# A change to a kernel

A Trainium2 kernel in raw Bass. Each change is traced through the code before it is run; then its result is given, and at the end why.

## The inputs

From the reference program:

~~~python
D_MODEL = 2048
BATCH = 1
SEQ = 256
DEPTH = 1
DEC_BATCH = 8
DEC_SEQ = 1
PAST_LEN = 2048
PAGE_SIZE = 128
HEAD_DIM = 128
N_HEADS = D_MODEL // HEAD_DIM
H_SB = N_HEADS // 2
H_FOX = N_HEADS - H_SB
D_SB = H_SB * HEAD_DIM
D_FOX = H_FOX * HEAD_DIM
D_IN = 3 * D_SB + 3 * D_FOX + H_FOX
SCALE = HEAD_DIM ** -0.5
Q_BLOCK = 128
N_GROUPS = 4
EXPERTS_PER_GROUP = 8
N_EXPERTS = N_GROUPS * EXPERTS_PER_GROUP
D_EXPERT = D_MODEL // 8
TOP_K_EXPERT = 2
RMS_EPS = 1e-6
kernel_name = "hymba_style_stickbreak_fox_hmoe_step"
_drawn_inputs = setup_inputs
def setup_inputs(seed: int = 0) -> dict:
    key = jax.random.key(seed)
    ks = jax.random.split(key, 24)
    n_pages = PAST_LEN // PAGE_SIZE
    n_used = DEC_BATCH * n_pages
    n_phys = n_used + max(1, n_used // 4)
    nrm = lambda k, shape, s=1.0: jax.random.normal(k, shape, jnp.float32) * s
    ds = D_MODEL ** -0.5
    page_table = jax.random.permutation(ks[0], n_phys)[:n_used].astype(jnp.int32).reshape(DEC_BATCH, n_pages)
    return {
        "x_prompt": nrm(ks[1], (BATCH, SEQ, D_MODEL)),
        "x_sample": nrm(ks[2], (DEC_BATCH, DEC_SEQ, D_MODEL)),
        "cache_sb_k": nrm(ks[3], (DEPTH, n_phys, PAGE_SIZE, H_SB, HEAD_DIM)),
        "cache_sb_v": nrm(ks[4], (DEPTH, n_phys, PAGE_SIZE, H_SB, HEAD_DIM)),
        "cache_fox_k": nrm(ks[5], (DEPTH, n_phys, PAGE_SIZE, H_FOX, HEAD_DIM)),
        "cache_fox_v": nrm(ks[6], (DEPTH, n_phys, PAGE_SIZE, H_FOX, HEAD_DIM)),
        "cache_fox_logf": jax.nn.log_sigmoid(3.0 + nrm(ks[7], (DEPTH, n_phys, PAGE_SIZE, H_FOX), 0.5)),
        "page_table": page_table,
        "norm_attn_g": 1.0 + nrm(ks[8], (DEPTH, D_MODEL), 0.02),
        "w_in": nrm(ks[9], (DEPTH, D_MODEL, D_IN), ds),
        "b_forget": 3.0 + nrm(ks[10], (DEPTH, H_FOX), 0.5),
        "g_sb_out": 1.0 + nrm(ks[11], (DEPTH, D_SB), 0.02),
        "g_fox_out": 1.0 + nrm(ks[12], (DEPTH, D_FOX), 0.02),
        "w_out": nrm(ks[13], (DEPTH, D_MODEL, D_MODEL), ds),
        "norm_ffn_g": 1.0 + nrm(ks[14], (DEPTH, D_MODEL), 0.02),
        "w_router_group": nrm(ks[15], (DEPTH, D_MODEL, N_GROUPS), ds),
        "b_router_group": nrm(ks[16], (DEPTH, N_GROUPS), 0.01),
        "w_router_expert": nrm(ks[17], (DEPTH, N_GROUPS, D_MODEL, EXPERTS_PER_GROUP), ds),
        "b_router_expert": nrm(ks[18], (DEPTH, N_GROUPS, EXPERTS_PER_GROUP), 0.01),
        "w_expert_gate": nrm(ks[19], (DEPTH, N_EXPERTS, D_MODEL, D_EXPERT), ds),
        "w_expert_up": nrm(ks[20], (DEPTH, N_EXPERTS, D_MODEL, D_EXPERT), ds),
        "w_expert_down": nrm(ks[21], (DEPTH, N_EXPERTS, D_EXPERT, D_MODEL), D_EXPERT ** -0.5),
        "norm_final_g": 1.0 + nrm(ks[22], (D_MODEL,), 0.02),
    }
def setup_inputs(seed=0):
    import zlib
    import numpy as np
    out = dict(_drawn_inputs(seed))
    spreads = {}
    factors = {'g_sb_out': 4.413,
     'b_router_group': 48.017,
     'norm_final_g': 7.909,
     'g_fox_out': 7.379,
     'norm_ffn_g': 3.379,
     'b_router_expert': 8.0}
    for name, (base, spread) in spreads.items():
        noise = np.random.default_rng([zlib.crc32(name.encode()), seed]).standard_normal(out[name].shape)
        drawn = base * np.exp(spread * noise) if base else spread * noise
        out[name] = __import__('jax').numpy.asarray(drawn.astype(out[name].dtype))
    for name, factor in factors.items():
        out[name] = (out[name] * factor).astype(out[name].dtype)
    return out
~~~

## The kernel

This version passes the check below. Parts that the changes do not touch are left out, as marked.

~~~python
import math
from contextlib import ExitStack
import concourse.bass as bass
from concourse import mybir
F32 = mybir.dt.float32
I32 = mybir.dt.int32
ALU = mybir.AluOpType
ACT = mybir.ActivationFunctionType
AX = mybir.AxisListType.X
P = 128
D = 2048
SEQ = 256
NB = 8
T = SEQ + NB
HD = 128
H = 8
KC = D // P
PAGES = 16
SCALE = HD ** -0.5
EPS = 1e-6
NG = 4
EPG = 8
NE = NG * EPG
FE = D // 8
SLOTS = 64
EXTRA = 10
BLOCKS = NE + EXTRA
CAP = SLOTS - NB
PAIRS = BLOCKS // 2
NEG = -1.0e30
TILES = [(0, P), (P, P), (SEQ, NB)]
# ... lines 32 to 37 left out
class Steps:
    def __init__(self, eng, sem):
        self.eng, self.sem, self.base, self.n = eng, sem, 0, 0
    def step(self, ins):
        self.n += 1
        ins.then_inc(self.sem, 1)
        self.eng.wait_ge(self.sem, self.base + self.n)
    def enter(self, i, first, per_turn):
        self.start = self.base + self.n
        self.base, self.n, self.per_turn = self.start - first * per_turn + i * per_turn, 0, per_turn
    def leave(self, turns):
        assert self.n == self.per_turn, f"steps in a turn: {self.n}, not {self.per_turn}"
        self.base, self.n = self.start + turns * self.per_turn, 0
def wait_past(eng, sem, value):
    if not isinstance(value, int) or value > 0:
        eng.wait_ge(sem, value)
# ... lines 54 to 81 left out
        mm = pe.matmul(banks[i][:, :], lastq[:, n:n + 1].to_broadcast([P, P]), qpart[:, i * 512:(i + 1) * 512],
                       start=True, stop=True)
    mm.then_inc(S["bcast"], 1)
def copy_queries(nc, act, S, banks, qb, n):
    act.wait_ge(S["bcast"], n + 1)
    wait_past(act, S["kused"], PAGES * n)
    for i in range(4):
        nc.scalar.activation(qb[:, i * 512:(i + 1) * 512], banks[i][:, :], ACT.Copy).then_inc(S["qb"], 1)
FIRST = [2, 2, 2, 2, 6, 6]
def load_expert(eng, a, ws, W, s, e):
    k = s
    if k % 3 == 2:
        dst = ws[:, s, :].rearrange("p (j d) -> p j d", j=2)
        src = a["w_expert_down"][0].rearrange("e (j p) d -> e p j d", p=P)[bass.ds(e, 1)].rearrange("a p j d -> (a p) j d")
    else:
        dst = ws[:, s, :]
        w = a["w_expert_gate" if k % 3 == 0 else "w_expert_up"][0].rearrange("e (p c) f -> e p (c f)", p=P)
        src = w[bass.ds(e, 1)].rearrange("a p f -> (a p) f")
    eng.dma_start(dst, src).then_inc(W[s], 16)
def load_out(eng, a, ws, W, j, s):
    w_out = a["w_out"][0].rearrange("(c p) n -> p c n", p=P)
    eng.dma_start(ws[:, s, :].rearrange("p (c n) -> p c n", n=256),
                  w_out[:, :, j * 256:(j + 1) * 256]).then_inc(W[s], 16)
def hybrid_step(nc, a, outs, u_rows, y_rows):
    (y_prompt, y_sample, sbk_p, sbv_p, fxk_p, fxv_p, logf_p, sbk_s, sbv_s, fxk_s, fxv_s, logf_s) = outs
    ctx = ExitStack()
    with ctx:
        def sem(name):
            return nc.alloc_semaphore(name=name)
        def sb(name, shape, dt=F32, where=ctx):
            return where.enter_context(nc.sbuf_tensor(name, shape, dt))
        bank = [ctx.enter_context(nc.psum_tensor(f"bank{i}", [P, 512], F32)) for i in range(8)]
        ident = sb("ident", [P, P])
# ... lines 115 to 121 left out
        lastq = sb("lastq", [P, NB + 1])
        seg = sb("seg", [P, H, PAGES + 1])
        gcol = sb("gcol", [P, 48])
        G_ATTN, G_FFN, G_GRP = 0, 16, 32
        xT = sb("xT", [P, KC, T])
        xn = sb("xn", [P, KC, T])
        qo = sb("qo", [P, 2 * H, T])
        lf = sb("lf", [P, 3, H])
        wr = sb("wr", [P, KC, 64])
        br = sb("br", [P, NG + NE])
        xg = sb("xg", [P, D])
        xgT = sb("xgT", [P, KC, P])
        idx = sb("idx", [P, PAIRS], I32)
        dest = sb("dest", [P, BLOCKS], I32)
        gates = sb("gates", [P, 3, 2])
        extra = sb("extra", [1, 2, EXTRA], I32)
        many = sb("many", [1, BLOCKS], I32)
        many2 = sb("many2", [1, PAIRS], I32)
        iota = sb("iota", [P, P])
# ... lines 141 to 146 left out
        ws = sb("ws", [P, 6, KC * 256])
        W = [sem(f"w_slot{i}") for i in range(6)]
        s_const = sem("s_const")
# ... lines 150 to 158 left out
        S = {n: sem("b_" + n) for n in B_SEMS.split()}
        E = {n: sem("d_" + n) for n in "xg xgp xgT".split()}
# ... lines 161 to 182 left out
        A = {n: sem("a_" + n) for n in (
# ... lines 184 to 186 left out
        with nc.Block() as block:
            @block.sync
            def _(sp):
                for t, (lo, n) in enumerate(TILES):
                    src = a["x_prompt"][0, lo:lo + n] if t < 2 else a["x_sample"].rearrange("b s d -> (b s) d")
                    sp.dma_start(xrow[0:n, t, :], src).then_inc(A[f"x{t}"], 16)
                for i, (name, r0, r1) in enumerate((("norm_attn_g", 0, 16), ("norm_ffn_g", 16, 32),
                                                    ("g_sb_out", 32, 40), ("g_fox_out", 40, 48))):
                    sp.dma_start(grow[r0:r1, :], a[name][0].rearrange("(c p) -> c p", p=P)).then_inc(A["g_in"], 16)
                for n in range(8):
                    if n >= 4:
                        sp.wait_ge(A["q_done"], 2 * (n - 4) + 2)
                    c0 = (n // 4) * 3 * H * HD + (n % 4) * 256
                    sp.dma_start(wq[:, n % 4, :, :], w_in[:, :, c0:c0 + 256]).then_inc(A[f"w{n % 4}"], 16)
                sp.wait_ge(A["tpose"], KC)
                sp.wait_ge(A["pt_in"], 16)
                for p in range(LEAD):
                    load_key_page(sp, S, kring, key_caches, ptr, p, n_phys)
                sp.wait_ge(A["lf"], 1)
                sp.dma_start(logf_p[0, 0].rearrange("(t p) h -> p t h", p=P), lf[:, 0:2, :]).then_inc(A["lst"], 16)
                sp.dma_start(logf_s[0].rearrange("b s h -> (b s) h"), lf[0:NB, 2, :]).then_inc(A["lst"], 16)
                sp.wait_ge(A["lst"], 32)
            @block.gpsimd
            def _(pool):
                own = Steps(pool, A["pool"])
                own.step(pool.memset(ones[:, :], 1.0))
                own.step(pool.memset(neg_sb[:, :], 0.0))
                def select(out, src, op, base, pattern, mult, fill):
                    own.step(pool.affine_select(out=out, in_=src, compare_op=op, fill=fill, base=base,
                                                pattern=pattern, channel_multiplier=mult))
                select(ident[:, :], ones[:, :], ALU.is_equal, 0, [[-1, P]], 1, 0.0)
                select(tri_ge[:, :], ones[:, :], ALU.is_ge, 0, [[-1, P]], 1, 0.0)
                select(tri_gt[:, :], ones[:, :], ALU.is_ge, -1, [[-1, P]], 1, 0.0)
                select(tri_le[:, :], ones[:, :], ALU.is_ge, 0, [[1, P]], -1, 0.0)
                select(tri_lt[:, :], ones[:, :], ALU.is_ge, -1, [[1, P]], -1, 0.0)
                select(neg_fx[:, :], neg_sb[:, :], ALU.is_ge, 0, [[-1, P]], 1, NEG)
                select(neg_sb[:, :], neg_sb[:, :], ALU.is_ge, -1, [[1, P]], -1, NEG)
                lv = later[:, :].rearrange("p (b j) -> p b j", j=PAGES)
                ov = ones[:, :].rearrange("p (b j) -> p b j", j=PAGES)
                select(lv, ov, ALU.is_ge, -1, [[PAGES, NB], [1, PAGES]], -1, 0.0)
                select(lv, lv, ALU.is_ge, 0, [[-PAGES, NB], [0, PAGES]], 1, 0.0)
                select(pick[:, :, :].rearrange("p i (g f) -> p i g f", g=2),
                       ones[:, 0:16].rearrange("p (i g f) -> p i g f", g=2, f=2), ALU.is_equal, 0,
                       [[-1, 4], [-64, 2], [-36, 2]], 1, 0.0)
                select(lastq4[:, :, :], ones[:, 0:32].rearrange("p (a h) -> p a h", h=NB), ALU.is_equal, -24,
                       [[-32, 4], [-1, NB]], 1, 0.0)
                own.step(pool.memset(lastq[:, :], 0.0))
                own.step(pool.memset(seg[:, :, :], 1.0))
                own.step(pool.memset(seg[:, :, 0:1], 0.0))
                own.step(pool.memset(fl[:, :], 0.0))
                own.step(pool.memset(lf[:, :, :], 0.0))
                own.step(pool.memset(wr[:, :, NG + NE:64], 0.0))
                pool.memset(ltot[:, :], 0.0).then_inc(s_const, 1)
                pool.wait_ge(A["ptc_in"], 16)
                pool.indirect_dma_start(
                    lfr[:, :], None, a["cache_fox_logf"][0].rearrange("n p h -> n (p h)"),
                    bass.IndirectOffsetOnAxis(ap=ptc[:, 0:1], axis=0)).then_inc(A["lfg"], 16)
            @block.scalar
            def _(act):
# ... lines 246 to 250 left out
                for i in range(4):
                    act.wait_ge(A["tcopy"], 4 * i + 4)
                    nc.scalar.activation(qo[:, 4 * i:4 * i + 4, :].rearrange("p c t -> p (c t)"),
                                         xT[:, 4 * i:4 * i + 4, :].rearrange("p c t -> p (c t)"), ACT.Square).then_inc(A["sq"], 1)
                act.wait_ge(A["ms"], 1)
                nc.scalar.activation(rst[:, :], rst[:, :], ACT.Sqrt).then_inc(A["sqrt"], 1)
                def heads(n):
                    for m in range(2):
                        h = 2 * n + m
                        act.wait_ge(A["q_done"], h + 1)
                        nc.scalar.activation(qo[:, h, :], bank[4 + h % 4][:, 0:T], ACT.Copy).then_inc(A["q_evac"], 1)
                def partial(i):
                    act.wait_ge(A["qp"], 2 * i + 2)
                    nc.scalar.activation(qpart[:, i * 512:(i + 1) * 512], bank[i][:, :], ACT.Copy).then_inc(A["qpc"], 1)
                heads(0)
                partial(0)
                act.dma_start(wr[:, :, 0:NG], a["w_router_group"][0].rearrange("(c p) g -> p c g", p=P)).then_inc(A["wr_in"], 16)
# ... lines 268 to 270 left out
                act.dma_start(br[:, 0:NG], a["b_router_group"].to_broadcast([P, NG])).then_inc(A["wr_in"], 16)
# ... lines 272 to 290 left out
            def _(pe):
# ... lines 292 to 301 left out
                pe.transpose(bank[4][:, 0:48], grow[:, :], ident[0:48, 0:48]).then_inc(A["gt"], 1)
                for c in range(KC):
                    if c % 4 == 0:
                        pe.wait_ge(A["sq"], c // 4 + 1)
# ... lines 306 to 322 left out
                pe.wait_ge(A["xn"], KC)
# ... lines 324 to 368 left out
            def _(dve):
                own = Steps(dve, A["dve"])
                for c in range(KC):
                    dve.wait_ge(A["tpose"], c + 1)
                    dve.tensor_copy(xT[:, c, :], bank[c % 4][:, 0:T]).then_inc(A["tcopy"], 1)
# ... lines 374 to 378 left out
                dve.tensor_scalar(rst[:, :], bank[5][:, 0:T], 1.0 / D, EPS, ALU.mult, ALU.add).then_inc(A["ms"], 1)
                dve.wait_ge(A["sqrt"], 1)
                own.step(dve.reciprocal(rstd[:, :], rst[:, :]))
                for c in range(KC):
                    dve.scalar_tensor_tensor(out=xn[:, c, :], in0=xT[:, c, :], scalar=gcol[:, G_ATTN + c:G_ATTN + c + 1],
                                             in1=rstd[:, :], op0=ALU.mult, op1=ALU.mult).then_inc(A["xn"], 1)
# ... lines 385 to 388 left out
                dve.tensor_copy(fpart[:, :], bank[0][:, 0:T]).then_inc(A["fpc"], 1)
# ... lines 390 to 415 left out
        done_with(nc, A)
        C = {n: sem("c_" + n) for n in C_SEMS.split()}
        attention_and_route(nc, a, ident, ones, tri_ge, tri_lt, neg_sb, neg_fx, pick, lastq, seg, gcol, xT, xn, qo, lf, qpart,
                            cTs, FB, ptr, ws, W, kring, qb, Z, key_caches, w_in, bank, S, C, E, wr, br, xg, xgT, idx, dest,
                            gates, extra, many, many2, iota, destc, drow, xs_pc, g_pc, sqs, srs, outs, u_rows)
# ... lines 421 to 427 stand in the diff
PHASES = 8
UNITS = 2 * PHASES
CH, R, ZB, CB, OB = 1, 4, 5, 6, 7
GSUM = PHASES + 4 * UNITS + 1
OUT = GSUM + 3
# ... lines 433 to 476 left out
def attention_and_route(nc, a, ident, ones, tri_ge, tri_lt, neg_sb, neg_fx, pick, lastq, seg, gcol, xT, xn, qo, lf, qpart,
                        cTs, FB, ptr, ws, W, kring, qb, Z, key_caches, w_in, bank, S, C, E, wr, br, xg, xgT, idx, dest,
                        gates, extra, many, many2, iota, destc, drow, xs_pc, g_pc, sqs, srs, outs, u_rows):
    (_, _, sbk_p, sbv_p, fxk_p, fxv_p, _, sbk_s, sbv_s, fxk_s, fxv_s, _) = outs
    ctx = ExitStack()
    with ctx:
        def sb(name, shape, dt=F32):
            return ctx.enter_context(nc.sbuf_tensor(name, shape, dt))
# ... lines 485 to 515 left out
        eid, rank, full, first, pre, in_blk, odd, blkn, small = (take(2, 2) for i in range(9))
# ... lines 517 to 545 left out
        fin = [sb(f"fin{i}", [P, H * NB]) for i in range(6)]
# ... lines 547 to 563 left out
        block = bstack.enter_context(nc.Block())
        @block.sync
        def _(sp):
            def value_page(s):
                u = s % 4
                if s >= 4:
                    sp.wait_ge(S["vused"], s - 3)
                page = sp.value_load(ptr[0:1, s:s + 1], min_val=0, max_val=n_phys - 1)
                for k in range(2):
                    sp.dma_start(vring[:, u, k, :],
                                 value_caches[k][bass.ds(page, 1)].rearrange("a p f -> (a p) f")).then_inc(S[f"v{u}"], 16)
            for s in range(STEPS):
                value_page(s)
                if s + LEAD < STEPS:
                    load_key_page(sp, S, kring, key_caches, ptr, s + LEAD, n_phys)
            sp.wait_ge(S["kused"], STEPS)
            for j in range(2):
                load_out(sp, a, ws, W, j, j)
            sp.wait_ge(S["vused"], STEPS)
            for j in range(2, 4):
                load_out(sp, a, ws, W, j, j)
            for j in range(4, 6):
                sp.wait_ge(C["sd"], j - 3)
                load_out(sp, a, ws, W, j, j)
            for k in range(6):
                sp.wait_ge(C["sd"], k + 3)
                load_expert(sp, a, ws, W, k, k // 3)
        @block.gpsimd
        def _(pool):
# ... lines 593 to 595 left out
            pool.memset(gates[:, :, :], 0.0).then_inc(S["pad"], 1)
# ... lines 597 to 621 left out
            pool.memset(r2[:, :, :], 0.0).then_inc(C["iota"], 1)
            pool.wait_ge(S["bcast"], NB)
            own.step(pool.memset(xg[:, :], 0.0))
            pool.wait_ge(C["idx"], 1)
            pool.wait_ge(C["rst"], 32)
            for n in range(2):
                wait_past(pool, E["xgp"], 4 * n)
                pool.indirect_dma_start(xg[:, :], None, u_rows[0:SEQ, :],
                                        bass.IndirectOffsetOnAxis(ap=idx[:, n:n + 1], axis=0),
                                        bounds_check=SEQ - 1, oob_is_err=False).then_inc(E["xg"], 16)
        @block.tensor
        def _(pe):
# ... lines 634 to 660 left out
            def rows(src):
# ... lines 662 to 664 left out
            def prompt_head(u, piece, g, h):
                key, val = key_of(u), vT[u % 2]
                if piece == 0:
# ... lines 668 to 672 left out
                    if g == 0:
                        pe.matmul(z[:, 0:SEQ], key[:, 0:P], qo[:, h, 0:SEQ], start=True, stop=True)
                        pe.matmul(z[:, SEQ:384], key[:, P:SEQ], qo[:, h, P:SEQ], start=True, stop=True).then_inc(S["sbz"], 1)
# ... lines 676 to 705 left out
            def sample_max(n):
                pe.wait_ge(S["mx"], n + 1)
                pe.transpose(bank[CH][0:H, 0:P], mxp[:, :], ident[:, :]).then_inc(S["mxT"], 1)
# ... lines 709 to 731 left out
            def square_sums(o):
                pe.wait_ge(C["sq2"], o + 1)
# ... lines 734 to 736 left out
            def out_rows(o):
                j, m = divmod(o, 2)
                if m == 0:
                    pe.wait_ge(W[4 + j % 2], 16 * (j // 2) + 16)
# ... lines 741 to 758 left out
            def token_rows(i):
                t, k = divmod(i, 4)
                pe.wait_ge(S["qb"], 4 * NB)
                if i >= 2:
                    pe.wait_ge(C["rcopy"], i - 1)
                for c in range(4):
                    mm = pe.transpose(bank[4 + i % 2][:, c * P:(c + 1) * P], xn[:, 4 * k + c, t * P:(t + 1) * P], ident[:, :])
                mm.then_inc(C["rt"], 1)
# ... lines 767 to 781 left out
            def bases():
                pe.wait_ge(C["ex"], 1)
                pe.matmul(bank[3][:, P:P + NE], ext[0:NE, :], tri_lt[0:NE, 0:NE], start=True, stop=True)
                pe.matmul(bank[3][:, P + NE:P + 2 * NE], ext[0:NE, :], ident[0:NE, 0:NE], start=True, stop=True).then_inc(C["pe2"], 1)
# ... lines 786 to 795 left out
            def first_tokens():
                pe.wait_ge(E["xg"], 16)
# ... lines 798 to 805 left out
            def sample_out():
# ... lines 807 to 809 left out
                pe.wait_ge(E["xgT"], 4)
                pe.wait_ge(C["son"], 1)
                for i, j in enumerate((6, 7, 0, 1, 2, 3, 4, 5)):
                    s = j if j < 6 else j - 2
                    if j < 6:
                        pe.wait_ge(W[s], 16 if s < 4 else 80)
# ... lines 816 to 891 left out
        def _(act):
# ... lines 893 to 902 left out
            def projected(s):
# ... lines 904 to 906 left out
                dst = (kT[0] if i == 0 else kT[1 + phi % 2]) if i < 2 else vT[i - 2]
                last = 2 * (phi - 2) + 1 if i == 1 else 2 * (phi - 1) + i % 2
# ... lines 909 to 957 left out
            def group_squares(g):
                wait_past(act, S["oc"], UNITS)
                nc.scalar.activation(xn[:, g * H:(g + 1) * H, 0:SEQ], qo[:, g * H:(g + 1) * H, 0:SEQ], ACT.Square).then_inc(C["gsq"], 1)
            def residual_square(o):
                act.wait_ge(C["h"], o + 1)
                nc.scalar.activation(xn[:, o, 0:SEQ], xT[:, o, 0:SEQ], ACT.Square).then_inc(C["sq2"], 1)
                if o % 2 and o // 2 + 2 < 8:
                    load_out(act, a, ws, W, o // 2 + 2, 4 + o // 2 % 2)
            def token_rows(i):
                t, k = divmod(i, 4)
                act.wait_ge(C["rt"], i + 1)
                h0 = 8 * t + 2 * k
                nc.scalar.activation(qo[:, h0:h0 + 2, 0:SEQ], bank[4 + i % 2][:, :].rearrange("p (a f) -> p a f", a=2),
                                     ACT.Copy).then_inc(C["rcopy"], 1)
                if k == 3:
                    act.wait_ge(C["rcopy"], i + 1)
                    act.dma_start(u_rows[t * P:(t + 1) * P, :].rearrange("p (a f) -> p a f", f=SEQ),
                                  qo[:, 8 * t:8 * t + 8, 0:SEQ]).then_inc(C["rst"], 16)
            def first_tokens():
                for k in range(4):
                    act.wait_ge(E["xgp"], k + 1)
                    nc.scalar.activation(xgT[:, 4 * k:4 * k + 4, :].rearrange("p c (b s) -> p c b s", b=2)[:, :, :, NB:SLOTS],
                                         bank[4 + k][:, :].rearrange("p (c b s) -> p c b s", c=4, b=2)[:, :, :, NB:SLOTS],
                                         ACT.Copy).then_inc(E["xgT"], 1)
            def sample_out():
                part = xn[:, :, :].rearrange("p c t -> p (c t)")
                act.wait_ge(C["sms"], 1)
                nc.scalar.activation(srs[:, :], srs[:, :], ACT.Sqrt).then_inc(C["ssqrt"], 1)
                for i, q in enumerate((3, 0, 1, 2)):
                    act.wait_ge(C["sd"], 2 * i + 2)
                    nc.scalar.activation(part[:, q * 512:(q + 1) * 512], bank[4 + q][:, :], ACT.Copy).then_inc(C["part"], 1)
                act.wait_ge(C["sms2"], 1)
                nc.scalar.activation(srs[:, 0:NB], srs[:, 0:NB], ACT.Sqrt).then_inc(C["ssqrt2"], 1)
# ... lines 991 to 994 left out
            act.wait_ge(S["pad"], 1)
            sample_weights(0)
            for s in range(STEPS):
# ... lines 998 to 1024 left out
                if s == GSUM + 2:
                    act.wait_ge(C["gms"], 2)
                    nc.scalar.activation(rst[:, :, :], rst[:, :, :], ACT.Sqrt).then_inc(C["gsqrt"], 1)
                if OUT < s <= OUT + KC:
                    residual_square(s - OUT - 1)
                if s == ROUTE - 2:
                    act.wait_ge(C["ms2"], 1)
                    nc.scalar.activation(rst[:, 0, :], rst[:, 0, :], ACT.Sqrt).then_inc(C["sqrt2"], 1)
# ... lines 1033 to 1044 left out
        def _(dve):
# ... lines 1046 to 1058 left out
            def sample_logs(n):
# ... lines 1060 to 1065 left out
                dve.tensor_scalar(diag[:, :], ident[0:H, 0:H], m8[:, 0:1], None, ALU.mult).then_inc(S["diag"], 1)
# ... lines 1067 to 1090 left out
            def prompt_head(u, piece, g, h):
# ... lines 1092 to 1097 left out
                if piece == 0:
# ... lines 1099 to 1107 left out
                    if g:
                        dve.tensor_tensor(QK[:, h, :], qo[:, H + h, SEQ:T], key_of(u)[:, SEQ:T], ALU.mult).then_inc(S["own_kv"], 1)
                        dve.wait_ge(S["evac"], 4 * (u // 2) + u % 2 + 3)
                        dve.tensor_copy(VN[:, h, :], vT[u % 2][:, SEQ:T]).then_inc(S["own_kv"], 1)
# ... lines 1112 to 1144 left out
            def residual(o):
                dve.wait_ge(C["od"], o + 1)
                dve.tensor_tensor(xT[:, o, 0:SEQ], xT[:, o, 0:SEQ], bank[2 + o % 2][:, 0:SEQ], ALU.add).then_inc(C["h"], 1)
# ... lines 1148 to 1150 left out
            def choose():
                dve.wait_ge(C["lgp"], 1)
                dve.wait_ge(C["iota"], 1)
# ... lines 1154 to 1224 left out
            def write_slots():
                dve.wait_ge(C["idxp"], 1)
                own.step(dve.tensor_scalar(dest[:, :], bank[7][:, PAIRS:PAIRS + BLOCKS], -1.0, drow[:, 0:1], ALU.mult, ALU.add))
                dve.tensor_scalar(idx[:, :], bank[7][:, 0:PAIRS], -1.0, float(T), ALU.mult, ALU.add).then_inc(C["idx"], 1)
            def sample_out():
# ... lines 1230 to 1236 left out
                dve.tensor_scalar(srs[:, :], bank[2][:, 0:2 * NB], 1.0 / (H * HD), EPS, ALU.mult, ALU.add).then_inc(C["sms"], 1)
# ... lines 1238 to 1250 left out
                dve.tensor_scalar(srs[:, 0:NB], bank[2][:, 16:16 + NB], 1.0 / D, EPS, ALU.mult, ALU.add).then_inc(C["sms2"], 1)
# ... lines 1252 to 1258 left out
            dve.wait_ge(S["pad"], 1)
# ... lines 1260 to 1271 left out
            for s in range(STEPS):
# ... lines 1273 to 1289 left out
                if s == GSUM + 2:
# ... lines 1291 to 1294 left out
                    for g in range(2):
                        dve.tensor_scalar(rst[:, g, :], bank[2 + g][:, 0:SEQ], 1.0 / (H * HD), EPS, ALU.mult, ALU.add).then_inc(C["gms"], 1)
# ... lines 1297 to 1299 left out
                if s == ROUTE - 2:
                    dve.wait_ge(C["ss2"], 1)
                    dve.tensor_scalar(rst[:, 0, :], bank[7][:, 0:SEQ], 1.0 / D, EPS, ALU.mult, ALU.add).then_inc(C["ms2"], 1)
                    dve.wait_ge(C["sqrt2"], 1)
                    own.step(dve.reciprocal(rstd[:, 0, :], rst[:, 0, :]))
                    dve.tensor_tensor(fold[:, :], ident[:, 0:NG + NE], ident[:, 64:64 + NG + NE], ALU.add).then_inc(C["lpc"], 1)
# ... lines 1306 to 1323 left out
                if s == STEPS - 10:
# ... lines 1325 to 1334 left out
                    own.step(dve.reciprocal(rec[:, :], den[:, :]))
                    own.step(dve.tensor_tensor(num2[:, :], VN[:, :, :].rearrange("p h n -> p (h n)"), ab[:, 1, :], ALU.mult))
            outputs(NB - 1)
            dve.wait_ge(S["extc"], NB)
            own.step(dve.tensor_tensor(hb(num), OF[:, :, :].rearrange("p b h -> p h b"), av, ALU.mult))
            own.step(dve.tensor_tensor(num[:, :], num[:, :], num2[:, :], ALU.add))
# ... lines 1341 to 1347 stand in the diff
    gf = sb("gf", [P, D])
    dctx = ExitStack()
    M = HALF + NB
    lg, re_, tmp, oh0, oh1 = (sb(f"s_{n}", [M, 1, k], where=dctx) for n, k in
                              (("lg", NG + NE), ("re", NE), ("tmp", NE), ("oh0", NE), ("oh1", NE)))
    rg, gsel, r2 = (sb(f"s_{n}", [M, 1, k], where=dctx) for n, k in (("rg", NG), ("gsel", NG), ("r2", 5)))
    gmx, top0, top1 = (sb(f"s_{n}", [M, 1], where=dctx) for n in ("gmx", "top0", "top1"))
    eid = sb("s_eid", [M, 1, 2], where=dctx)
    gu = [sb(f"gu{k}", [P, 256], where=dctx) for k in range(2)]
    si = [sb(f"si{k}", [P, 2, SLOTS], where=dctx) for k in range(2)]
    hT = [sb(f"hT{k}", [P, 2, SLOTS], where=dctx) for k in range(2)]
    ys = [sb(f"ys{k}", [P, 1024], where=dctx) for k in range(2)]
    pad = sb("pad", [1, 8], where=dctx)
    E = {**E, **{n: sem("d_" + n) for n in (
# ... lines 1362 to 1367 stand in the diff
        with eng.If(in_use(eng, 0) > 0):
            with eng.Fori(EXP_PAIRS, PAIRS) as n:
                with eng.If(in_use(eng, 2 * (n - EXP_PAIRS)) > 0):
                    pair(n)
    with nc.Block() as block:
        @block.sync
        def _(sp):
            def free(k, n):
                sp.wait_ge(E[f"gu{k // 3}"] if k % 3 < 2 else E[f"y{k // 3}"], n)
            with sp.Fori(1, EXP_PAIRS) as n:
                for k in range(6):
                    free(k, n)
                    load_expert(sp, a, ws, W, k, 2 * n + k // 3)
            def pair(n):
                for blk_ in range(2):
                    e = sp.value_load(extra[0:1, 0, bass.ds((n - EXP_PAIRS) * 2 + blk_, 1)], min_val=0, max_val=NE - 1)
                    for k in range(3 * blk_, 3 * blk_ + 3):
# ... lines 1385 to 1390 stand in the diff
                pool.indirect_dma_start(xg[0:rows, :], None, u_rows[0:SEQ, :],
                                        bass.IndirectOffsetOnAxis(ap=idx[0:rows, n:n + 1], axis=0),
                                        bounds_check=SEQ - 1, oob_is_err=False).then_inc(E["xg"], 16)
            def tokens(n):
                rest = pool.value_load(many2[0:1, n:n + 1], min_val=0, max_val=1)
                wait_past(pool, E["xgp"], 4 * n)
                with pool.If(rest > 0):
# ... lines 1398 to 1400 left out
            def scatter(n, k, rows):
                pool.indirect_dma_start(y_half, bass.IndirectOffsetOnAxis(ap=dest[0:rows, 2 * n + k:2 * n + k + 1], axis=0),
                                        ys[k][0:rows, :], None,
                                        bounds_check=4 * T - 1, oob_is_err=False).then_inc(E[f"yst{k}"], 16)
            def store(n):
                for k in range(2):
                    rest = pool.value_load(many[0:1, 2 * n + k:2 * n + k + 1], min_val=0, max_val=1)
                    pool.wait_ge(E[f"yc{k}"], 2 * n + 2)
                    with pool.If(rest > 0):
# ... lines 1410 to 1415 stand in the diff
                    tokens(n + 2)
                store(n)
            for k in range(2):
# ... lines 1419 to 1430 stand in the diff
                pe.wait_ge(E["xg"], 16 * n + 16)
                wait_past(pe, E["yc0"], 2 * stored)
                wait_past(pe, E["yc1"], 2 * stored)
                xv = xg[:, :].rearrange("s (p c) -> s c p", c=KC)
                for k in range(4):
                    for c in range(4):
                        out = bank[4 + k][:, c * P:(c + 1) * P].rearrange("p (b h s) -> p h b s", b=2, h=2)
                        mm = pe.transpose(out, xv[:, 4 * k + c, :], ident[:, :])
                    mm.then_inc(E["xgp"], 1)
            def gate_up(k, n):
                wg, wu = 3 * k, 3 * k + 1
                pe.wait_ge(W[wg], 16 * (n + FIRST[wg]))
                pe.wait_ge(W[wu], 16 * (n + FIRST[wu]))
                for c in range(KC):
                    lhs = xgT[:, c, k * SLOTS:(k + 1) * SLOTS]
# ... lines 1446 to 1455 left out
            def down(k, n):
                wd = 3 * k + 2
                pe.wait_ge(W[wd], 16 * (n + FIRST[wd]))
                pe.wait_ge(E[f"h{k}"], n + 1)
                for dc in range(2):
                    for j in range(2):
                        for q in range(4):
                            h0, d0 = q // 2 * HALF, j * D + q % 2 * 1024 + dc * 512
                            mm = pe.matmul(bank[4 + 2 * k + dc][q * HALF:(q + 1) * HALF, :], hT[k][:, j, h0:h0 + HALF],
                                           ws[:, wd, d0:d0 + 512], start=(j == 0), stop=(j == 1))
                mm.then_inc(E[f"y{k}"], 1)
            def sample_rows():
                part = xn[:, :, :].rearrange("p c t -> p (c t)")
                for c in range(KC):
                    mm = pe.matmul(bank[3][:, c * NB:(c + 1) * NB], part[:, c * P:(c + 1) * P], lastq[:, 0:NB], start=True, stop=True)
                mm.then_inc(E["sf"], 1)
            def sample_logits():
                pe.wait_ge(E["sun"], 1)
                for c in range(KC):
                    for r0 in (0, HALF):
# ... lines 1476 to 1484 stand in the diff
                if first:
                    sample_logits()
                turn_over(0, n)
                if ahead:
                    tokens(n + 1, n)
                if first:
                    pe.wait_ge(E["slc"], 3)
# ... lines 1492 to 1497 stand in the diff
                tokens(n, n)
                pair(n, False)
# ... lines 1500 to 1506 stand in the diff
            def tokens(n):
                wait_past(act, E["gu1"], n)
                for k in range(4):
                    act.wait_ge(E["xgp"], 4 * n + k + 1)
                    nc.scalar.activation(xgT[:, 4 * k:4 * k + 4, :].rearrange("p c (b s) -> p c b s", b=2)[:, :, :, NB:SLOTS],
                                         bank[4 + k][:, :].rearrange("p (c b s) -> p c b s", c=4, b=2)[:, :, :, NB:SLOTS],
                                         ACT.Copy).then_inc(E["xgT"], 1)
            def silu(k, n):
                act.wait_ge(E[f"t{k}"], n + 1)
# ... lines 1516 to 1522 stand in the diff
                silu(1, n)
                act.wait_ge(E["y1"], n + 1)
                wait_past(act, E["yst1"], 16 * n)
                for i in range(2):
                    nc.scalar.activation(ys[1][:, i * 512:(i + 1) * 512], bank[6 + i][:, :], ACT.Copy).then_inc(E["yc1"], 1)
            def lone_pair(n):
                tokens(n)
                pair(n, False)
            act.dma_start(gf[:, :], a["norm_final_g"].rearrange("(a d) -> a d", a=1).to_broadcast([P, D])).then_inc(E["gf"], 16)
            act.wait_ge(E["sr2"], 1)
            nc.scalar.activation(r2[:, :, :], r2[:, :, :], ACT.Exp).then_inc(E["sr2e"], 1)
# ... lines 1534 to 1541 stand in the diff
            def sample_norm():
                xs, un = xT[:, :, SEQ:T], xn[:, :, SEQ:T]
                dve.wait_ge(E["sf"], 1)
                own.step(dve.tensor_tensor(xs, xs, bank[3][:, 0:P].rearrange("p (c n) -> p c n", n=NB), ALU.add))
                own.step(dve.tensor_tensor(sqs[:, :, :], xs, over(gcol[:, G_FFN:G_FFN + KC], NB), ALU.mult))
                to_all = srs[:, 0:NB].rearrange("p (o n) -> p o n", o=1).to_broadcast([P, KC, NB])
                dve.tensor_tensor(un, sqs[:, :, :], to_all, ALU.mult).then_inc(E["sun"], 1)
            def sample_route():
# ... lines 1550 to 1558 left out
                for r0 in (0, HALF):
                    dve.tensor_tensor(lg[r0:r0 + NB, 0, :], bank[3][r0:r0 + NB, P:P + NG + NE], br[r0:r0 + NB, :], ALU.add).then_inc(E["slc"], 1)
# ... lines 1561 to 1576 left out
                dve.tensor_tensor(gates[0:M, 2:3, 1], gates[0:M, 2:3, 0], r2[:, :, NG], ALU.mult).then_inc(E["dst"], 1)
            def pair(n, first=False):
                for k in range(2):
                    dve.wait_ge(E[f"gu{k}"], n + 1)
                    wait_past(dve, E[f"t{k}"], n)
                    dve.tensor_copy(gu[k][:, :], bank[2 * k][:, 0:256]).then_inc(E[f"guc{k}"], 1)
                    if first:
                        (sample_norm, sample_route)[k]()
                for k in range(2):
                    dve.wait_ge(E[f"si{k}"], n + 1)
                    wait_past(dve, E[f"y{k}"], n)
                    uv = bank[2 * k + 1][:, 0:256].rearrange("p (j s) -> p j s", j=2)
                    dve.tensor_tensor(hT[k][:, :, :], si[k][:, :, :], uv[:, :, SLOTS:P], ALU.mult).then_inc(E[f"h{k}"], 1)
                dve.wait_ge(E["y0"], n + 1)
                wait_past(dve, E["yst0"], 16 * n)
                for i in range(2):
                    dve.tensor_copy(ys[0][:, i * 512:(i + 1) * 512], bank[4 + i][:, :]).then_inc(E["yc0"], 1)
            pair(0, True)
# ... lines 1595 to 1675 stand in the diff
        "norm_final_g"]
_KV_P, _KV_S = (1, 1, SEQ, H, HD), (1, NB, 1, H, HD)
_OUTS = [(1, SEQ, D), (NB, 1, D), _KV_P, _KV_P, _KV_P, _KV_P, (1, 1, SEQ, H), _KV_S, _KV_S, _KV_S, _KV_S, (1, NB, 1, H)]
def kernel(**inputs):
    import numpy as _np
# ... lines 1681 to 1691 left out
    y_rows = nc.dram_tensor("y_rows", (2 * T, D), F32).ap()
# ... lines 1693 to 1695 left out
~~~

## The check

Each version is built for the chip and then run in the instruction-level simulator with its race detector on. The run must end, and the outputs must be finite and agree with the reference within bounds. A version can fail by a data race, a semaphore race, a deadlock, NaN or inf, wrong values, a read of memory that it has not written, or a refusal by the build. The simulator fills memory that was never written with NaN and refuses most reads of bytes that still belong to an earlier tile.

## Change 1, to the kernel above

~~~diff
--- before.py
+++ after.py
@@ -421,7 +421,7 @@
         done_with(nc, S)
         done_with(nc, C)
         bctx.close()
-        experts(nc, ctx, ws, W, a, ident, iota, gcol, lastq, xT, xn, xgT, xg, wr, br, bank, sem, E, idx, dest, gates, extra,
+        experts(nc, ctx, ws, W, a, ident, iota, gcol, lastq, xT, xn, qo, xgT, xg, wr, br, bank, sem, E, idx, dest, gates, extra,
                 many, many2, destc, drow, sqs, srs, y_prompt, y_sample, u_rows, y_rows)
 STEPS = NB * PAGES
 LEAD = 20
@@ -1341,7 +1341,7 @@
             own.step(dve.tensor_tensor(qo[:, H:2 * H, SEQ:T], hb(num), hb(rec), ALU.mult))
             sample_out()
         bstack.close()
-def experts(nc, ctx, ws, W, a, ident, iota, gcol, lastq, xT, xn, xgT, xg, wr, br, bank, sem, E, idx, dest, gates, extra,
+def experts(nc, ctx, ws, W, a, ident, iota, gcol, lastq, xT, xn, qo, xgT, xg, wr, br, bank, sem, E, idx, dest, gates, extra,
             many, many2, destc, drow, sqs, srs, y_prompt, y_sample, u_rows, y_rows):
     def sb(name, shape, dt=F32, where=ctx):
         return where.enter_context(nc.sbuf_tensor(name, shape, dt))
@@ -1362,6 +1362,16 @@
         "gu0 gu1 guc0 guc1 t0 t1 si0 si1 h0 h1 y0 y1 yc0 yc1 yst0 yst1 pad gf sf sun sl slc sr2 sr2e dst dve").split()}}
     y_half = y_rows.rearrange("r (c d) -> (r c) d", c=2)
     EXP_PAIRS = NE // 2
+    hrow = [qo[:, :, :].rearrange("p c t -> p (c t)")[:, t * D:(t + 1) * D] for t in range(2)]
+    hrow.append(xn[:, :, :].rearrange("p c t -> p (c t)")[:, D:2 * D])
+    rows = ws[:, :, :].rearrange("p s (a d) -> p (s a) d", d=D)
+    hr = rows[:, 0:3, :]
+    yr = rows[:, 3:9, :].rearrange("p (t k) d -> p t k d", k=2)
+    junk = rows[:, 9, :]
+    ssq = sb("ssq", [P, 3])
+    rms = sb("rms", [P, 3])
+    F = {n: sem("e_" + n) for n in ("hp hc all g20 g21 g00 g01 g10 g11 sum0 sum1 sum2 sq0 sq1 sq2 ms0 ms1 ms2 "
+                                    "sqrt0 sqrt1 sqrt2 rec2 out0 out1 out2 st dve pool").split()}
     def in_use(eng, i):
         return eng.value_load(extra[0:1, 1, bass.ds(i, 1)], min_val=0, max_val=1)
     def extra_pairs(eng, pair):
@@ -1385,6 +1395,17 @@
                         free(k, n)
                         load_expert(sp, a, ws, W, k, e)
             extra_pairs(sp, pair)
+            sp.wait_ge(F["all"], 1)
+            for t in (2, 0, 1):
+                lo, n = TILES[t]
+                for k in range(2):
+                    sp.dma_start(yr[0:n, t, k, :], y_rows[k * T + lo:k * T + lo + n, :]).then_inc(F[f"g{t}{k}"], 16)
+            for t in (0, 2, 1):
+                lo, n = TILES[t]
+                sp.wait_ge(F[f"out{t}"], 1)
+                dst = y_prompt[0, lo:lo + n] if t < 2 else y_sample.rearrange("b s d -> (b s) d")
+                sp.dma_start(dst, hr[0:n, t, :]).then_inc(F["st"], 16)
+            sp.wait_ge(F["st"], 48)
         @block.gpsimd
         def _(pool):
             def gather(n, rows):
@@ -1410,6 +1431,7 @@
                         scatter(n, k, P)
                     with pool.Else():
                         scatter(n, k, SLOTS)
+            used = [in_use(pool, 2 * i) for i in range(PAIRS - EXP_PAIRS)]
             pool.wait_ge(E["dst"], 1)
             for n in range(EXP_PAIRS):
                 if n + 2 < EXP_PAIRS:
@@ -1419,12 +1441,28 @@
                 pool.wait_ge(E[f"yst{k}"], 16 * EXP_PAIRS)
             pool.memset(pad[:, 0:1], 0.0).then_inc(E["pad"], 1)
             for n in range(EXP_PAIRS, PAIRS):
-                with pool.If(in_use(pool, 2 * (n - EXP_PAIRS)) > 0):
+                with pool.If(used[n - EXP_PAIRS] > 0):
                     tokens(n)
                     store(n)
                     for k in range(2):
                         pool.wait_ge(E[f"yst{k}"], 16 * n + 16)
                     pool.memset(pad[:, n - EXP_PAIRS + 1:n - EXP_PAIRS + 2], 0.0).then_inc(E["pad"], 1)
+            pool.memset(pad[:, 7:8], 0.0).then_inc(F["all"], 1)
+            own = Steps(pool, F["pool"])
+            out, y0, y1 = hr[0:NB, 2, :], yr[0:NB, 2, 0, :], yr[0:NB, 2, 1, :]
+            pool.wait_ge(F["hc"], 12)
+            pool.wait_ge(F["g20"], 16)
+            own.step(pool.tensor_scalar(y0, y0, gates[0:NB, 2, 0:1], None, ALU.mult))
+            own.step(pool.tensor_tensor(out, y0, hrow[2][0:NB, :], ALU.add))
+            pool.wait_ge(F["g21"], 16)
+            own.step(pool.tensor_scalar(y1, y1, gates[0:NB, 2, 1:2], None, ALU.mult))
+            pool.tensor_tensor(out, out, y1, ALU.add).then_inc(F["sum2"], 1)
+            pool.wait_ge(F["sq2"], 1)
+            pool.tensor_scalar(rms[0:NB, 2:3], ssq[0:NB, 2:3], 1.0 / D, EPS, ALU.mult, ALU.add).then_inc(F["ms2"], 1)
+            pool.wait_ge(E["gf"], 16)
+            own.step(pool.tensor_tensor(out, out, gf[0:NB, :], ALU.mult))
+            pool.wait_ge(F["rec2"], 1)
+            pool.tensor_scalar(out, out, ssq[0:NB, 2:3], None, ALU.mult).then_inc(F["out2"], 1)
         @block.tensor
         def _(pe):
             def tokens(n, stored):
@@ -1476,9 +1514,21 @@
                         mm = pe.matmul(bank[3][r0:r0 + NB, P:P + NG + NE], xn[:, c, SEQ:T], wr[:, c, 0:NG + NE],
                                        start=(c == 0), stop=(c == KC - 1))
                 mm.then_inc(E["sl"], 1)
-            def pair(n, ahead, first=False):
+            def token_rows():
+                pe.wait_ge(E["yc0"], 2 * EXP_PAIRS - 2)
+                pe.wait_ge(E["yc1"], 2 * EXP_PAIRS - 2)
+                for i in range(12):
+                    lo, n = TILES[i // 4]
+                    if i >= 4:
+                        pe.wait_ge(F["hc"], i - 3)
+                    for c in range(4):
+                        mm = pe.transpose(bank[4 + i % 4][0:n, c * P:(c + 1) * P], xT[:, 4 * (i % 4) + c, lo:lo + n], ident[:, :])
+                    mm.then_inc(F["hp"], 1)
+            def pair(n, ahead, first=False, last=False):
                 pe.wait_ge(E["xgT"], 4 * n + 4)
                 gate_up(0, n)
+                if last:
+                    token_rows()
                 if first:
                     sample_rows()
                 gate_up(1, n)
@@ -1492,6 +1542,8 @@
                 turn_over(1, n)
                 if ahead:
                     pe.wait_ge(E["xgT"], 4 * n + 8)
+                if last:
+                    pe.wait_ge(F["hc"], 12)
                 down(0, n)
                 down(1, n)
             def lone_pair(n):
@@ -1500,7 +1552,7 @@
             pair(0, True, True)
             with pe.Fori(1, EXP_PAIRS - 1) as n:
                 pair(n, True)
-            pair(EXP_PAIRS - 1, False)
+            pair(EXP_PAIRS - 1, False, last=True)
             extra_pairs(pe, lone_pair)
         @block.scalar
         def _(act):
@@ -1516,7 +1568,15 @@
                 wait_past(act, E[f"h{k}"], n)
                 gv = bank[2 * k + 1][:, 0:256].rearrange("p (j s) -> p j s", j=2)
                 nc.scalar.activation(si[k][:, :, :], gv[:, :, 0:SLOTS], ACT.Silu).then_inc(E[f"si{k}"], 1)
-            def pair(n, ahead):
+            def token_rows():
+                for i in range(12):
+                    t, k = divmod(i, 4)
+                    n = TILES[t][1]
+                    act.wait_ge(F["hp"], i + 1)
+                    nc.scalar.activation(hrow[t][0:n, k * 512:(k + 1) * 512], bank[4 + k][0:n, :], ACT.Copy).then_inc(F["hc"], 1)
+            def pair(n, ahead, last=False):
+                if last:
+                    token_rows()
                 silu(0, n)
                 if ahead:
                     tokens(n + 1)
@@ -1534,8 +1594,16 @@
             pair(0, True)
             with act.Fori(1, EXP_PAIRS - 1) as n:
                 pair(n, True)
-            pair(EXP_PAIRS - 1, False)
+            pair(EXP_PAIRS - 1, False, True)
             extra_pairs(act, lone_pair)
+            for t in (2, 0, 1):
+                n = TILES[t][1]
+                act.wait_ge(F[f"sum{t}"], 1)
+                if t != 2:
+                    act.wait_ge(F["sq2" if t == 0 else "sq0"], 1)
+                nc.scalar.activation(junk[0:n, :], hr[0:n, t, :], ACT.Square, accum_out=ssq[0:n, t:t + 1]).then_inc(F[f"sq{t}"], 1)
+                act.wait_ge(F[f"ms{t}"], 1)
+                nc.scalar.activation(rms[0:n, t:t + 1], rms[0:n, t:t + 1], ACT.Sqrt).then_inc(F[f"sqrt{t}"], 1)
         @block.vector
         def _(dve):
             own = Steps(dve, E["dve"])
@@ -1595,81 +1663,30 @@
             with dve.Fori(1, EXP_PAIRS) as n:
                 pair(n)
             extra_pairs(dve, pair)
+            fin = Steps(dve, F["dve"])
+            def add(t):
+                dve.wait_ge(F[f"g{t}0"], 16)
+                dve.wait_ge(F["hc"], 4 * t + 4)
+                fin.step(dve.scalar_tensor_tensor(out=hr[:, t, :], in0=yr[:, t, 0, :], scalar=gates[:, t, 0:1],
+                                                  in1=hrow[t], op0=ALU.mult, op1=ALU.add))
+                dve.wait_ge(F[f"g{t}1"], 16)
+                dve.scalar_tensor_tensor(out=hr[:, t, :], in0=yr[:, t, 1, :], scalar=gates[:, t, 1:2],
+                                         in1=hr[:, t, :], op0=ALU.mult, op1=ALU.add).then_inc(F[f"sum{t}"], 1)
+            def norm(t):
+                dve.wait_ge(F[f"sq{t}"], 1)
+                dve.tensor_scalar(rms[:, t:t + 1], ssq[:, t:t + 1], 1.0 / D, EPS, ALU.mult, ALU.add).then_inc(F[f"ms{t}"], 1)
+                dve.wait_ge(F[f"sqrt{t}"], 1)
+                fin.step(dve.reciprocal(ssq[:, t:t + 1], rms[:, t:t + 1]))
+                dve.wait_ge(E["gf"], 16)
+                dve.scalar_tensor_tensor(out=hr[:, t, :], in0=hr[:, t, :], scalar=ssq[:, t:t + 1],
+                                         in1=gf[:, :], op0=ALU.mult, op1=ALU.mult).then_inc(F[f"out{t}"], 1)
+            add(0)
+            add(1)
+            dve.wait_ge(F["sqrt2"], 1)
+            dve.reciprocal(ssq[0:NB, 2:3], rms[0:NB, 2:3]).then_inc(F["rec2"], 1)
+            norm(0)
+            norm(1)
     dctx.close()
-    ORDER = [2, 0, 1]
-    with ExitStack() as ectx:
-        rows = ws[:, :, :].rearrange("p s (a d) -> p (s a) d", d=D)
-        hr = rows[:, 0:3, :]
-        yr = rows[:, 3:9, :].rearrange("p (t k) d -> p t k d", k=2)
-        junk = rows[:, 9, :]
-        ssq = sb("ssq", [P, 3], where=ectx)
-        rms = sb("rms", [P, 3], where=ectx)
-        F = {n: sem("e_" + n) for n in "hp half g20 g21 g00 g01 g10 g11 sum sq ms sqrt out st dve".split()}
-        with nc.Block() as block:
-            @block.sync
-            def _(sp):
-                for t in ORDER:
-                    lo, n = TILES[t]
-                    for k in range(2):
-                        sp.dma_start(yr[0:n, t, k, :], y_rows[k * T + lo:k * T + lo + n, :]).then_inc(F[f"g{t}{k}"], 16)
-                for i, t in enumerate(ORDER):
-                    lo, n = TILES[t]
-                    sp.wait_ge(F["out"], i + 1)
-                    dst = y_prompt[0, lo:lo + n] if t < 2 else y_sample.rearrange("b s d -> (b s) d")
-                    sp.dma_start(dst, hr[0:n, t, :]).then_inc(F["st"], 16)
-                sp.wait_ge(F["st"], 48)
-            @block.tensor
-            def _(pe):
-                for i in range(12):
-                    lo, n = TILES[ORDER[i // 4]]
-                    if i >= 8:
-                        pe.wait_ge(F["half"], i - 7)
-                    for c in range(4):
-                        mm = pe.transpose(bank[i % 8][0:n, c * P:(c + 1) * P], xT[:, 4 * (i % 4) + c, lo:lo + n], ident[:, :])
-                    mm.then_inc(F["hp"], 1)
-            @block.scalar
-            def _(act):
-                for i, t in enumerate(ORDER):
-                    n = TILES[t][1]
-                    act.wait_ge(F["sum"], i + 1)
-                    if i:
-                        act.wait_ge(F["sq"], i)
-                    nc.scalar.activation(junk[0:n, :], hr[0:n, t, :], ACT.Square, accum_out=ssq[0:n, t:t + 1]).then_inc(F["sq"], 1)
-                    act.wait_ge(F["ms"], i + 1)
-                    nc.scalar.activation(rms[0:n, t:t + 1], rms[0:n, t:t + 1], ACT.Sqrt).then_inc(F["sqrt"], 1)
-            @block.vector
-            def _(dve):
-                own = Steps(dve, F["dve"])
-                def add(i):
-                    t = ORDER[i]
-                    n = TILES[t][1]
-                    dve.wait_ge(F[f"g{t}0"], 16)
-                    for k in range(4):
-                        dve.wait_ge(F["hp"], 4 * i + k + 1)
-                        col = slice(k * 512, (k + 1) * 512)
-                        dve.scalar_tensor_tensor(out=hr[0:n, t, col], in0=yr[0:n, t, 0, col], scalar=gates[0:n, t, 0:1],
-                                                 in1=bank[(4 * i + k) % 8][0:n, :], op0=ALU.mult, op1=ALU.add).then_inc(F["half"], 1)
-                    dve.wait_ge(F["half"], 4 * i + 4)
-                    dve.wait_ge(F[f"g{t}1"], 16)
-                    dve.scalar_tensor_tensor(out=hr[0:n, t, :], in0=yr[0:n, t, 1, :], scalar=gates[0:n, t, 1:2],
-                                             in1=hr[0:n, t, :], op0=ALU.mult, op1=ALU.add).then_inc(F["sum"], 1)
-                def norm(i):
-                    t = ORDER[i]
-                    n = TILES[t][1]
-                    dve.wait_ge(F["sq"], i + 1)
-                    dve.tensor_scalar(rms[0:n, t:t + 1], ssq[0:n, t:t + 1], 1.0 / D, EPS, ALU.mult, ALU.add).then_inc(F["ms"], 1)
-                    dve.wait_ge(F["sqrt"], i + 1)
-                    own.step(dve.reciprocal(ssq[0:n, t:t + 1], rms[0:n, t:t + 1]))
-                    if i == 0:
-                        dve.wait_ge(E["gf"], 16)
-                    dve.scalar_tensor_tensor(out=hr[0:n, t, :], in0=hr[0:n, t, :], scalar=ssq[0:n, t:t + 1],
-                                             in1=gf[0:n, :], op0=ALU.mult, op1=ALU.mult).then_inc(F["out"], 1)
-                add(0)
-                add(1)
-                norm(0)
-                add(2)
-                norm(1)
-                norm(2)
 _INS = ["x_prompt", "x_sample", "cache_sb_k", "cache_sb_v", "cache_fox_k", "cache_fox_v", "cache_fox_logf",
         "norm_attn_g", "w_in", "b_forget", "g_sb_out", "g_fox_out", "w_out", "norm_ffn_g", "w_router_group",
         "b_router_group", "w_router_expert", "b_router_expert", "w_expert_gate", "w_expert_up", "w_expert_down",
~~~

### Trace

1. The diff, hunk by hunk.
   - `experts` now also takes `qo`, at the call and in the signature.
   - New views: `hrow` (two in `qo`, one in `xn`), and `hr`, `yr`, `junk` in `ws`. `ssq` and `rms` are now allocated in `ctx`. `F` has 28 semaphores where it had 15.
   - sync: waits `F["all"]`, then six loads of `y_rows` and three stores.
   - gpsimd: `used` is loaded early. It increments `all` through `pad[:, 7:8]` and does the sample tile's sum and norm.
   - tensor: `token_rows` on banks 4 to 7 in the last pair, and a wait for `hc` 12 before `down`.
   - scalar: `token_rows` copies, then squares and roots in the order 2, 0, 1.
   - vector: `add` and `norm` for tiles 0 and 1, and one reciprocal for tile 2. The old final block is removed.

2. Views. `qo` is [P, 16, 264], which is 4224 floats flat; `hrow[0]` is 0:2048 and `hrow[1]` is 2048:4096, both inside. `hrow[2]` is `xn` flat 2048:4096. `ws` has 6 x 4096 floats, so 12 rows of 2048. `hr` takes rows 0-2, `yr` rows 3-8, `junk` row 9, all disjoint. Slot 0 holds rows 0-1, slot 1 rows 2-3, slot 2 rows 4-5, slot 3 rows 6-7, slot 4 rows 8-9.

3. Is anything in `qo` or `xn` still read when `hrow` is written? `qo` was not reachable in `experts` before, and its last uses are in the previous block; the store to `u_rows` is covered by the gather's `pool.wait_ge(C["rst"], 32)`. For `xn`, pair 0 reads it twice: `sample_rows` reads flat 0:2048, and `sample_logits` reads `xn[:, c, SEQ:T]`, whose columns reach into 2048:4096. The copies to `hrow[2]` wait for `hp` 9 to 12, which come from transposes of pair 15. The Trainium skill's tensor engine page says matmuls start and complete in program order, so those reads are over. The vector engine's writes of `un` reached PE through `E["sun"]`. Closed.

4. Is `xT` final when transposed? The prompt columns do not change in the printed lines of this block. The sample columns change in `own.step(dve.tensor_tensor(xs, xs, ...))`, before `sun`, which `sample_logits` waits for in pair 0. Closed.

5. Banks 4 to 7 in the last pair. Before `token_rows`, their last users were `tokens(15, 14)`, drained by ACT (`xgT` >= 64 at the head of pair 15), and then `down(0, 14)` and `down(1, 14)`. Pairs 0 to 14 give 15 x 2 = 30 increments on each of `yc0` and `yc1`, and the waits are `2 * EXP_PAIRS - 2` = 30. Both counts mean that every copy through pair 14 is complete.
   - i=0..3 fill banks 4..7 without a further wait.
   - i=4 reuses bank 4 and waits `hc` 1, the copy of i=0.
   - i=7 waits 4; i=11 waits 8, the copy of i=7 from bank 7.
   - `down(0, 15)` comes after `hc` 12.
   - A lone pair 16 calls `tokens(16, 16)`, which waits `yc0` and `yc1` for 32.

   No bank is written while another engine reads it. For t=2 the output is [8, 128] at partitions 0:8, from a [128, 8] input, as in the old transpose.

6. Could the last pair deadlock? ACT runs `token_rows` before `silu(0, 15)`. PE supplies `hp` after `gate_up(0, 15)`, and needs `yc0` 30 from the vector engine's pair 14. That copy waits `yst0` 16 x 14 = 224, the stores 0 to 13; store 13 needs `yc` 28, from pairs 0 to 13. `yc1` 30 is in ACT's own pair 14, issued before its `token_rows`. The largest `hc` wait inside the transposes is 8, and ACT's copies need only `hp`. The body of `gate_up` is partly left out; anything that it could need of ACT from pair 14 has already been issued. No cycle is seen.

7. `ws` reuse. sync loads into rows 3-8 after `all`. Pool increments `all` after waiting `yst0` and `yst1` for 256, and for 16n+16 in each extra pair used. A scatter follows `yc`, `yc` follows `y`, and `y` is on the last matmul of `down`, after `gate_up` of the same pair. The chain therefore covers all PE reads of `ws`, and the expert loads that PE waited for. Is there a load that nobody consumes? The sync loop loads pairs 1 to 15, all of them consumed, and an extra pair loads only under the same flag. Closed. The same `yst` counts show all scatters landed in `y_rows`, as the Trainium skill's DMA page asks: wait for the full completion count before a dependent DMA.

8. `used`. Pool reads `extra[0:1, 1, 2i]` for i = 0..4, which no printed line of this block writes. Other engines nest under `in_use(0)`, Pool does not; the removed line did not either, and the index is the same, so the decision is unchanged. Five values stay live across other `value_load` calls. They are distinct Python values made before the branches. How registers are allotted is not printed. `pad` is [1, 8]; columns 0 to 5 are used before, 7 is in range.

9. Sample tile on Pool. All operands are in SBUF. `gates[0:NB, 2, :]` was last written by the instruction that increments `dst`, which Pool waited for earlier. `hrow[2]` is ready at `hc` 12, and `y0` and `y1` at `g20` and `g21` 16.
   - y0 scaled, step; out = y0 + hrow, step; y1 scaled, step; out += y1 gives `sum2`. Each step waits for completion, which the skill's GPSIMD page requires only across cores but is safe here.
   - ACT squares after `sum2` and gives `sq2`. Pool reads `ssq` into `rms` after `sq2`, then overwrites `out` with out x gf; the square has finished reading it.
   - The vector reciprocal overwrites `ssq[0:NB, 2:3]` after `sqrt2`, which follows `ms2`, so Pool's read is over. The last multiply waits `rec2`, and `out2` releases the store.

   Does the result match? (h + g0 y0 + g1 y1) x gf x 1/rms is the old formula. Closed.

10. Tiles 0 and 1 on the vector engine. `add(0)` waits `g00` 16 and `hc` 4, `add(1)` waits `g10` 16 and `hc` 8: `hrow[0]` takes copies 0-3 and `hrow[1]` 4-7. The write to `hr[:, 0, :]`, slot 0, follows a DMA issued after `all`, so step 7 covers it. Between the two sums stands `fin.step`. `norm` waits `sq{t}`, so ACT has read `hr`; `reciprocal` follows `sqrt{t}`, then a step, then the scaling. Each semaphore here has one producer.

11. Do the closing engines meet? ACT's order 2, 0, 1 asks for `sum2` and `ms2`, both from Pool, without the vector engine. The vector engine does `add(0)`, `add(1)`, waits `sqrt2`, then `norm(0)` answers `sq0` with `ms0`, and `norm(1)` likewise. `junk` is rewritten only after `sq2`, then after `sq0`. sync waits `out0`, `out2`, `out1`, then `st` 48 = 3 x 16. No cycle.

12. Build points. Thirteen more semaphores; the total cannot be formed, with lists left out. `ssq` and `rms` are 24 bytes a partition. They are allocated after the `dctx` tensors and outlive `dctx.close()`, an out-of-order release; whether that matters is not printed, and no tensor is allocated by `experts` afterwards. `rows` as an outer name is shadowed by the parameters of `gather` and `scatter`, so it does no harm.

13. Weighing. No fault was found. The riskiest new access is the transposes into banks 4-7 amid the last pair, closed by `pe.wait_ge(E["yc0"], 2 * EXP_PAIRS - 2)` with its `yc1` twin and by the `hc` 12 wait before `down`. Next is the reuse of `ws`, closed by `sp.wait_ge(F["all"], 1)`. What remains is the unseen semaphore total and the release order. The forecast is a pass.

Verdict before the run: it passes the check (chance of passing: 86 in 100).

### Result

The version was refused by the build.

~~~text
AssertionError: sbuf pad freed in non-stack order
  line 1710, in kernel: hybrid_step(nc, a, outs, u_rows, y_rows)
  line 424, in hybrid_step: experts(nc, ctx, ws, W, a, ident, iota, gcol, lastq, xT, xn, qo, xgT, xg, wr, br, bank, sem, E, idx, dest, gates, extra,
  line 1689, in experts: dctx.close()
~~~

## Trying a fix

Step 12 named this release order but left open whether it matters. `ssq` and `rms` are allocated in `ctx` above the `dctx` tensors, so `dctx.close()` (line 1689) frees `pad` beneath two live tensors. Giving both to `dctx` frees them first, after their last use.

~~~diff
--- before.py
+++ after.py
@@ -1369,6 +1369,6 @@
     yr = rows[:, 3:9, :].rearrange("p (t k) d -> p t k d", k=2)
     junk = rows[:, 9, :]
-    ssq = sb("ssq", [P, 3])
-    rms = sb("rms", [P, 3])
+    ssq = sb("ssq", [P, 3], where=dctx)
+    rms = sb("rms", [P, 3], where=dctx)
     F = {n: sem("e_" + n) for n in ("hp hc all g20 g21 g00 g01 g10 g11 sum0 sum1 sum2 sq0 sq1 sq2 ms0 ms1 ms2 "
                                     "sqrt0 sqrt1 sqrt2 rec2 out0 out1 out2 st dve pool").split()}
~~~

The exit stack releases in reverse, so `rms` and `ssq` go before `pad`. The block that uses them has ended by then, and `gf` lies below them in `ctx`. Allocation order and peak space stay the same, and building got past the new semaphores. What remains is a fault that the refusal hid, such as Pool's five values kept live as `used`, or a race in the moved tail; the traced waits make either unlikely. Chance of passing: 84 in 100.

The patched version passed the check.

The run confirms that with `ssq` and `rms` in `dctx` the version builds and passes; it was not run on a chip. The pass also shows that the five values in `used` and the moved tail raise no objection in the check. The patch cures the fault, adds no ordering between engines and gives up no part of the change. Allocating both beside `gf`, before `dctx = ExitStack()`, is another place to mend it.

## Why change 1 failed

SBUF tensors allocated the way this kernel does it have to be freed last in, first out; the rule comes from the build's own refusal. The order of allocation decides, whatever is allocated later. Before the change, the two tensors were made with `where=ectx` after `dctx.close()`, so no live tensor was newer than those that `dctx` freed.

On a chip. The build refuses this version, so no program exists and nothing reaches a chip.

The trace in hindsight. Step 12 had the order right and let it go. It weighed that "no tensor is allocated by `experts` afterwards", but later allocations are beside the point: the free itself is refused. Step 13 then ranked it as a remainder.

The printed code gave a strong hint. `bctx.close()` stands before the call of `experts`, and the old code opened `ectx` only after `dctx.close()`. Both keep the stacks nested, and the change broke that nesting in `experts`.

A recount bears out steps 1 and 12 on the semaphores: 15 names in the old `F` and 28 in the new one, thirteen more. The patched version keeps all 28 and passes, so the unseen total was no obstacle.

To carry over. When a change moves an SBUF allocation or alters its `where` stack, list all live tensors in allocation order and check at each `close()` that the tensors it frees are the newest ones; put a tensor that a shorter stack can hold into that stack, and allocate a longer-lived one before the shorter stack's first tensor or after the shorter stack is closed.
